# A change to a kernel

A Trainium2 kernel in raw Bass. Each change is traced through the code before it is run; then its result is given, and at the end why.

## The inputs

From the reference program:

~~~python
D_MODEL = 1024
BATCH = 1
SEQ = 256
DEPTH = 2
N_MIXERS = 2
SB_HEADS = 16
SB_HEAD_DIM = D_MODEL // SB_HEADS
SB_BLOCK = 128
RET_HEADS = 4
RET_QK_DIM = D_MODEL // RET_HEADS
RET_V_DIM = 2 * D_MODEL // RET_HEADS
RET_CHUNK = 128
ROPE_BASE = 10000.0
MLP_HIDDEN = 4 * D_MODEL
RMS_EPS = 1e-6
GN_EPS = 1e-6
N_SB_LAYERS = (DEPTH + N_MIXERS - 1) // N_MIXERS
N_RET_LAYERS = DEPTH // N_MIXERS
F32 = jnp.float32
N_A_LAYERS = DEPTH // 2
N_B_LAYERS = DEPTH - N_A_LAYERS
EPS = 1e-6
NEG_INF = -1e30
ROPE_THETA = 10000.0
GLA_HEADS = 4
GLA_DK = D_MODEL // (2 * GLA_HEADS)
GLA_DV = D_MODEL // GLA_HEADS
GLA_GATE_RANK = 16
GLA_TAU = 16.0
GLA_CHUNK = 64
GLA_IN = 2 * GLA_HEADS * GLA_DK + 2 * GLA_HEADS * GLA_DV + GLA_GATE_RANK
NSA_HEADS = 16
NSA_KV_HEADS = 4
NSA_GROUP = NSA_HEADS // NSA_KV_HEADS
NSA_HEAD_DIM = D_MODEL // NSA_HEADS
CMP_BLOCK = 32
CMP_STRIDE = 16
CMP_HIDDEN = 4 * NSA_HEAD_DIM
SEL_BLOCK = 64
SEL_TOPK = 16
WINDOW = 512
NSA_QCHUNK = 32
FFN_DIM = 2816
def setup_inputs(seed=0):
    out = dict(first_inputs(seed))
    for name, value in second_inputs(seed + 1).items():
        if name != "x":
            out[name + "_2"] = value
    return out
def setup_inputs(seed=0):
    import zlib
    import numpy as np
    out = dict(_drawn_inputs(seed))
    spreads = {}
    factors = {'norm_ffn_2': 3.129,
     'gla_norm_2': 4.837,
     'kv_norm_2': 8.0,
     'cmp_pe_k_2': 64.0,
     'cmp_pe_v_2': 64.0,
     'ffn_conv_b_2': 3.095,
     'norm_final_2': 8.678}
    for name, (base, spread) in spreads.items():
        noise = np.random.default_rng([zlib.crc32(name.encode()), seed]).standard_normal(out[name].shape)
        drawn = base * np.exp(spread * noise) if base else spread * noise
        out[name] = __import__('jax').numpy.asarray(drawn.astype(out[name].dtype))
    for name, factor in factors.items():
        out[name] = (out[name] * factor).astype(out[name].dtype)
    return out
~~~

## The kernel

This version passes the check below. Parts that the changes do not touch are left out, as marked.

~~~python
import numpy as np
import concourse.bass as bass
from concourse import mybir
F32 = mybir.dt.float32
F32R = mybir.dt.float32r
I32 = mybir.dt.int32
ALU = mybir.AluOpType
ACT = mybir.ActivationFunctionType
AX = mybir.AxisListType
T = 256
D = 1024
P = 128
TT = T // P
KT = D // P
# ... lines 15 to 21 left out
MLP_C = 4 * D // 512
FFN_TILES = 2816 // P
FFN_C = FFN_TILES // 2
CMP = 16
# ... lines 26 to 44 left out
C_CADD = C_CAUSAL + 384
# ... lines 46 to 48 left out
G_SB = 0
G_MLP = (16, 80)
# ... lines 51 to 56 left out
def build(nc, ws, small, narrow, tables, decay, rows, x_in, out):
    from contextlib import ExitStack
    ctx = ExitStack()
    with ctx:
        def sb(name, shape, dt=F32):
            return ctx.enter_context(nc.sbuf_tensor(name, shape, dt))
        def sem(name):
            return ctx.enter_context(nc.semaphore(name))
# ... lines 65 to 71 stand in the diff
        tab = sb("tab", [P, TAB])
        rowg = sb("rowg", [P, D])
        stat = sb("stat", [P, 96])
        power = sb("power", [P, 16])
        ones = sb("ones", [P, P])
        arena = sb("arena", [P, ARENA])
        ps = ctx.enter_context(nc.psum_tensor("ps", [P, 8, 512], F32))
# ... lines 79 to 83 left out
        def region(at, *dims):
            n = int(np.prod(dims))
            assert at + n <= ARENA, (at, n)
            v = arena[:, at:at + n]
            if len(dims) == 2:
                v = v.rearrange("p (a b) -> p a b", b=dims[1])
            if len(dims) == 3:
                v = v.rearrange("p (a b c) -> p a b c", b=dims[1], c=dims[2])
            return v
        xs = region(0, TT, D)
        out_junk = region(8192, TT, D)
        rt_scale, scale = region(12288, T), region(17024, T)
        narrow_raw = region(8192, N_TOTAL)
# ... lines 97 to 102 stand in the diff
        sb_left = region(9216, 2, 384)
        sb_a = [region(9984 + 768 * s, 2, 384) for s in range(2)]
        sb_at = [region(11520 + 768 * s, 2, 384) for s in range(2)]
        rt_q, rt_k = region(0, KT, T), region(2048, KT, T)
# ... lines 107 to 140 left out
        ns_q, ns_qr = region(10496, KT, T), region(12544, KT, T)
        ns_t2 = [region(14592, 2, T), region(15616, 2, T)]
        ns_gt, ns_pre = region(15104, T), region(15104, 2, T)
        ns_h = region(15616, 4, 2, 64)
        ns_kc = region(16128, NSA_KV, 2 * CMP)
        ns_hv = region(16256, 2, 2, P)
# ... lines 147 to 153 stand in the diff
        loaded, rest_loaded, narrow_in = sem("small_loaded"), sem("small_rest_loaded"), sem("narrow_loaded")
        x_loaded = [[sem(f"x_loaded{t}{c}") for c in range(2)] for t in range(TT)]
        quarter_done = sem("quarter_of_stage_done")
# ... lines 157 to 159 left out
        done = sem("piece_done")
# ... lines 161 to 164 left out
        scale_done, scale_ready = sem("token_scale_spread"), sem("token_scale_ready")
        gains_ready, ones_ready = sem("gains_ready"), sem("ones_ready")
        xT_hi, xT_lo = sem("xT_hi"), sem("xT_lo")
        h_ready = sem("h_ready")
        pow_ready = sem("power_ready")
        act_step, dve_step = sem("act_step"), sem("dve_step")
# ... lines 171 to 176 stand in the diff
        def plus(n, turn, each):
            return n if turn is None else turn * each + n
        class Hidden:
# ... lines 180 to 182 left out
            def up(self, c):
                return self.g0 + 2 * c + self.dn * max(c - self.ahead, 0)
# ... lines 185 to 195 left out
        mlp_h = [Hidden(g, MLP_C, 2, 1, 2, 1) for g in G_MLP]
# ... lines 197 to 199 left out
        SCALE_OF = {0: 0, 2: 1, 5: 2, 6: 3, 7: 4, 8: 5}
# ... lines 201 to 282 left out
        nsa_pT = sem("nsa_pT")
        nsa_pT_copied = sem("nsa_pT_copied")
# ... lines 285 to 293 stand in the diff
            def x_half(t, c):
                v = slice(c * 512, (c + 1) * 512)
                sp.dma_start(h[:, t, v], x_in[t * P:(t + 1) * P, v]).then_inc(x_loaded[t][c], 16)
            def stream(q, turn=None):
                if turn is not None or q >= RAW:
                    sp.wait_ge(lo_ready, plus(q - RAW + 1, turn, RAW))
                g, c = q // 2, (q % 2) * HALF
                src = ws[g][:, c:c + HALF] if turn is None else \
# ... lines 302 to 324 left out
        def _(pool):
# ... lines 326 to 343 left out
            for u in range(8):
                dst = rt_q if u < 4 else rt_k
# ... lines 346 to 349 left out
                gp.tensor_tensor(v[:, 1, :], b[:, 0:T], a[:, T:2 * T], ALU.add).then_inc(ret_qk, 1)
# ... lines 351 to 422 left out
        def _(pe):
            mm = nc.tensor.matmul
# ... lines 425 to 427 left out
            def turn_over(n, t, base=4, part=range(KT)):
                for k in part:
                    if n == 0 and k % 4 == 0:
                        pe.wait_ge(x_loaded[t][k // 4], 16)
                    elif n not in (0, "7b") and k % 4 == 0:
                        pe.wait_ge(h_ready, H_AT[4 if n == 5 else n] - 3 + 2 * t + k // 4)
                    if t == 1 and k % 2 == 0:
                        pe.wait_ge(xT_lo, xt_at(n, 0, k // 2))
                    r = nc.tensor.transpose(ps[:, base + k // 2, t * T + (k % 2) * P:t * T + (k % 2 + 1) * P],
                                            h[:, t, k * P:(k + 1) * P], ident)
                    if k % 2 == 1:
                        r.then_inc(xt_done, 1)
            lower, upper = range(KT // 2), range(KT // 2, KT)
            def x_tiles(n, k, t=1):
                if k % 2 == 0:
                    pe.wait_ge(xT_lo, xt_at(n, t, k // 2))
            def spread(n, b=2):
                if n == 5:
                    pe.wait_ge(fold_ready, 1)
                else:
                    pe.wait_ge(rstd_ready, 2 * n + 2)
                for t in range(TT):
                    v = (rfold if n == 5 else rstd)[:, t:t + 1].broadcast_to([P, P])
                    r = nc.tensor.transpose(ps[:, b, t * P:(t + 1) * P], v, ident)
                r.then_inc(scale_done, 1)
            def split(g, e):
                pe.wait_ge(lo_ready, 2 * g + e + 1)
            def mm3(o, lh, ll, rh, rl, start, stop):
                mm(o, lh, rh, start=start, stop=False, skip_group_check=True)
                mm(o, lh, rl, start=False, stop=False, skip_group_check=True)
                return mm(o, ll, rh, start=False, stop=stop, skip_group_check=True)
            def transposed(g, b, first=None, mid=None, src=(x_hi, x_lo)):
                s = g % RING
                for j in range(2):
                    if j == 1 and mid is not None:
                        mid()
                    for k in range(KT):
                        if j == 0 and k % 4 == 0:
                            split(g, k // 4)
                        if first is not None and j == 0:
                            x_tiles(first, k)
                        c = k * 256 + j * P
# ... lines 470 to 489 stand in the diff
                    s = (g + e) % RING
                    for t in range(TT):
                        if e == 0 and waits[t] is not None:
                            pe.wait_ge(*waits[t])
                        for k in range(4):
                            if t == 0 and k % 2 == 0:
                                split(g + e, k // 2)
                            x = 4 * e + k
                            if first is not None:
                                x_tiles(first, x, t)
# ... lines 500 to 504 left out
                        if t == 1:
                            r.then_inc(done, 1)
                        if then is not None and (e, t) in then:
                            then[e, t]()
            def add(g, tiles, t, k, first, last, src=(y_hi, y_lo)):
# ... lines 510 to 514 left out
            def accumulate(g, tiles, first, mid=None, src=(y_hi, y_lo)):
# ... lines 516 to 521 left out
                r.then_inc(done, 1)
            def close(pieces, n, waits=(None, None), src=(y_hi, y_lo)):
                for i, (g, tiles) in enumerate(pieces):
                    for k in range(2):
                        split(g, k)
                        if waits[k] is not None:
# ... lines 528 to 530 left out
                for c in range(2):
                    for i, (g, tiles) in enumerate(pieces):
                        end = i == len(pieces) - 1
                        for k in range(2):
                            at = k * D + c * 512
# ... lines 536 to 540 left out
                            if c == 1 and k == 1:
                                r.then_inc(done, 1)
                            if n is None:
                                continue
                            if len(pieces) == 1:
                                if c == 0 and k == 1:
                                    turn_over(n, 0)
                                if c == 1 and k == 0:
                                    turn_over(n, 1, part=lower)
                            elif i == 0 and k == 1:
                                if c == 0:
                                    turn_over(n, 0)
                                else:
                                    turn_over(n, 1, part=lower)
# ... lines 555 to 568 stand in the diff
                    pe.wait_ge(ready, at + 2 * c + 2)
                    if c == 0 and n in SCALE_OF:
                        pe.wait_ge(scale_ready, SCALE_OF[n] + 1)
                    pieces = [(st.down(c_) + i, st.tiles(c_)[2 * i:2 * i + 2])
                              for c_ in range(c if c < st.chunks - 1 else st.chunks - st.closing, c + 1)
                              for i in range(st.dn)]
                    if c == st.chunks - 1:
                        close(pieces, following)
                    else:
                        for i, (g, tiles) in enumerate(pieces):
                            accumulate(g, tiles, c == 0 and i == 0)
                st.run(up, down)
# ... lines 581 to 590 left out
            turn_over(0, 0, part=lower)
            for _ in range(12):
                mm(ps[:, 3, 0:P], ones[:, :], ones[:, :], start=True, stop=True, skip_group_check=True)
            def sb_first(g, banks):
                def quarter(t, q):
                    for x in (2 * q, 2 * q + 1):
                        s, k = (g + q // 2) % RING, x % 4
                        x_tiles(0, x, t)
                        r = mm3(ps[:, banks[t], :], x_hi[:, x, t * P:(t + 1) * P], x_lo[:, x, t * P:(t + 1) * P],
# ... lines 600 to 615 stand in the diff
                quarter(1, 3).then_inc(done, 1)
            def sb_z_(p):
                pe.wait_ge(sb_qk, 2 * (p // 2) + 2)
                if p >= 2:
                    pe.wait_ge(sb_out_copied, p - 1)
                for i in range(2):
                    b, o = 4 + 2 * (p % 2) + i, 64 * i
                    mm(ps[:, b, 0:P], sb_q[o:o + 64, p, 0:P], sb_k[o:o + 64, p, 0:P], start=True, stop=True,
                       skip_group_check=True)
                    r = mm(ps[:, b, P:384], sb_q[o:o + 64, p, P:T], sb_k[o:o + 64, p, :], start=False, stop=True,
                           skip_group_check=True)
# ... lines 627 to 634 left out
            def sb_av(p):
                pe.wait_ge(sb_turned_in, p + 1)
                pe.wait_ge(sb_v_in, 2 if p < 4 else 4)
                for i in range(2):
                    c, a = (2 * p + i) * 64, sb_at[p % 2][:, i, :]
                    o0, o1 = (ps[64 * i:64 * i + 64, 4 + 2 * (p % 2) + t, 384:512] for t in range(TT))
                    mm(o0, sb_v[:, 0, c:c + 64], a[:, 0:P], start=True, stop=True, skip_group_check=True)
                    mm(o1, sb_v[:, 0, c:c + 64], a[:, P:T], start=True, stop=False, skip_group_check=True)
                    r = mm(o1, sb_v[:, 1, c:c + 64], a[:, T:384], start=False, stop=True, skip_group_check=True)
                r.then_inc(sb_out, 1)
            def sb_next(p):
                if p + 1 < 6:
# ... lines 647 to 655 stand in the diff
            transposed(G_SB + 5, 1)
            sb_next(0)
            transposed(G_SB + 6, 2, mid=lambda: sb_av(0))
            sb_next(1)
            transposed(G_SB + 7, 3, mid=lambda: sb_av(1))
# ... lines 661 to 663 left out
            natural(G_SB + 8, (0, 1), ((sb_qk, 3), (sb_qk, 4)),
# ... lines 665 to 677 left out
            for t in range(TT):
                for k in range(2):
                    if t == 0:
                        split(G_SB + 14, k)
                    pe.wait_ge(sb_out_copied, 6)
                    r = add(G_SB + 14, (4, 5), t, k, False, False)
                if t == 0:
                    sb_av(6)
                    sb_turn(7)
# ... lines 687 to 693 stand in the diff
                if u >= 4:
                    pe.wait_ge(ret_freed, u - 3)
                transposed(G_RET + 2 + u, 4 + u % 4)
            def ret_score():
                for hd in range(RET_HEADS):
                    for k in range(2):
                        mm(ps[:, hd, 0:T], rt_k[:, 2 * hd + k, 0:P], rt_q[:, 2 * hd + k, :], start=k == 0, stop=k == 1)
                    for k in range(2):
                        r = mm(ps[:, hd, T:384], rt_k[:, 2 * hd + k, P:T], rt_q[:, 2 * hd + k, P:T],
# ... lines 703 to 733 left out
            accumulate(G_RET + 25, (2, 3), False, mid=lambda: ret_turn(2))
            accumulate(G_RET + 26, (4, 5), False)
            accumulate(G_RET + 27, (6, 7), False, mid=lambda: ret_turn(3))
            pe.wait_ge(ret_yT_lo, 6)
            accumulate(G_RET + 28, (0, 1), False)
# ... lines 739 to 745 stand in the diff
                    for j in range(2):
                        c = S_ALPHA + (2 * i + j) * P
                        r = mm(ps[:, (7, 4)[i], j * T:(j + 1) * T], sm[0:16, c:c + P], gl_low, start=True, stop=True,
                               skip_group_check=True)
                    r.then_inc(gla_small_proj, 1)
            def gla_level_(p, l):
# ... lines 752 to 758 left out
                elif p == 0:
                    pe.wait_ge(scale_ready, SCALE_OF[5] + 1)
                else:
                    pe.wait_ge(gla_alpha, 2)
                for i in range(2):
                    hd = 2 * p + i
                    for t in range(TT):
                        at = 2 * i + t
# ... lines 767 to 779 left out
            def gla_out(p):
# ... lines 781 to 783 left out
                for i in range(2):
                    hd = 2 * p + i
                    for t in range(TT):
# ... lines 787 to 790 left out
                        r = mm(o, gl_a[:, hd, t * P:(t + 1) * P], v[:, t, :], start=t == 0, stop=True,
                               skip_group_check=True)
# ... lines 793 to 840 left out
            pe.wait_ge(scale_ready, SCALE_OF[7] + 1)
# ... lines 842 to 847 left out
            def ns_swap(i):
# ... lines 849 to 853 left out
                mm(ps[:, b, :], swap, src, start=True, stop=True).then_inc(nsa_swapped, 1)
            def ns_first(i, e):
# ... lines 856 to 864 left out
                r.then_inc(done, 1)
# ... lines 866 to 883 left out
            def ns_cmp_qk(c):
# ... lines 885 to 888 left out
                for t in range(TT):
                    for j in range(4):
                        pr, at = 4 * c + j, j * 2 * CMP
# ... lines 892 to 900 left out
            def ns_qk(it):
                pr, br = it // 2, it % 2
# ... lines 903 to 909 left out
                pe.wait_ge(nsa_roped, pr // 2 + 1)
# ... lines 911 to 930 left out
            def ns_pv(pr):
                pe.wait_ge(nsa_pT_copied, max(2 * pr + 2, 4))
                pe.wait_ge(nsa_pT_copied2, max(2 * pr + 2, 4))
                pe.wait_ge(nsa_cmp_pT_copied, pr // 4 + 1)
                if pr:
                    pe.wait_ge(nsa_oT_lo, pr)
# ... lines 937 to 949 left out
            def ns_fill():
# ... lines 951 to 959 left out
                if n % 4 == 3:
                    r.then_inc(done, 1)
# ... lines 962 to 1017 left out
        def _(act):
# ... lines 1019 to 1025 left out
            def sumsq(n):
                for t in range(TT):
                    if n > 0:
                        act.wait_ge(h_ready, H_AT[n] - (2 if n != 5 else 1) * (1 - t))
                    A(xs[:, t, :], h[:, t, :], ACT.Square, accum_out=ssq[:, t:t + 1]).then_inc(ss_ready, 1)
            def hi_half(q):
                c = (q % 2) * HALF
                act.wait_ge(weights_in[q % RAW], 16 * (q // RAW + 1))
                A(w_hi[:, q // 2 % RING, c:c + HALF], ring[:, q % RAW, :], ACT.Copy).then_inc(hi_ready, 1)
            def hi(g):
                hi_half(2 * g)
                hi_half(2 * g + 1)
            def refill(g):
                if g + RING < G_END:
                    act.wait_ge(done, g + 1)
# ... lines 1041 to 1044 left out
            def tiles(n, t, dst=x_hi, base=4, part=range(4)):
                for b in part:
                    act.wait_ge(xt_done, xt_at(n, t, b))
                    for k in (2 * b, 2 * b + 1):
                        r = A(dst[:, k, t * P:(t + 1) * P], ps[:, base + b, t * T + (k % 2) * P:t * T + (k % 2 + 1) * P],
                              ACT.Copy, scale=gain(n, k))
                    r.then_inc(xT_hi, 1)
            def norm(n, *late):
                tiles(n, 0)
                tiles(n, 1)
                for g in late[:-1]:
                    refill(g)
                sumsq(4 if n == 5 else n)
# ... lines 1058 to 1069 stand in the diff
                        act.wait_ge(narrow_in, 16)
# ... lines 1071 to 1084 stand in the diff
                    if c < st.chunks - st.closing:
                        for i in range(st.dn):
# ... lines 1087 to 1093 stand in the diff
                def par(u, j):
                    c = S_CONV + n * FFN_TILES * 8 + 8 * u + j
                    return sm[:, c:c + 1]
                def product_hi(u):
                    act.wait_ge(pr, at + u + 1)
# ... lines 1099 to 1105 stand in the diff
                        r.then_inc(base, 1)
                        if u:
                            product_hi(u - 1)
                        refill(st.up(c) + u % 2)
                        act.wait_ge(conv_done, at + u + 1)
                        A(silu[:, u % 2, :], conv[:, u % 2, 0, :], ACT.Silu).then_inc(sl, 1)
                    if u == units - 1:
                        product_hi(u)
                def down(c):
                    if c < st.chunks - st.closing:
# ... lines 1116 to 1120 left out
            tiles(0, 0, part=(0, 1))
            hi_half(0)
            hi_half(1)
            tiles(0, 1, part=(0, 1))
            tiles(0, 0, part=(2, 3))
            hi_half(2)
            tiles(0, 1, part=(2, 3))
            hi_half(3)
# ... lines 1129 to 1136 stand in the diff
            act.wait_ge(rstd_ready, 2)
            for t in range(TT):
                evac(t, G_SB + 1, sb_v[:, t, 0:512], sb_v_in, scale=rstd[:, t:t + 1])
            act.wait_ge(scale_done, 1)
            A(scale, ps[:, 4, 0:T], ACT.Copy).then_inc(scale_ready, 1)
            for g in range(1, 4):
                refill(G_SB + g)
            def pair_banks(p):
                return ps[:, 4 + 2 * (p % 2):6 + 2 * (p % 2), 0:384]
            def sb_sigmoids(p):
                act.wait_ge(sb_z, p + 1)
                A(sb_keep[p % 2], pair_banks(p), ACT.Sigmoid, scale=-1.0).then_inc(sb_kept, 1)
                A(sb_sig[p % 2], pair_banks(p), ACT.Sigmoid).then_inc(sb_taken, 1)
            def sb_copy(p):
                act.wait_ge(sb_turned, p + 1)
                A(sb_at[p % 2], pair_banks(p), ACT.Copy).then_inc(sb_turned_in, 1)
            def sb_hi(p):
                act.wait_ge(sb_out, p + 1)
                A(y_hi[:, p, :].rearrange("p (t q) -> p t q", q=P), ps[:, 4 + 2 * (p % 2):6 + 2 * (p % 2), 384:512],
                  ACT.Copy).then_inc(sb_out_hi, 1)
# ... lines 1157 to 1191 left out
            def ret_scale(hd):
                act.wait_ge(ret_rstd, hd + 1)
                for t in range(TT):
                    v = rt_g[:, t, hd * 512:(hd + 1) * 512]
                    A(v, v, ACT.Copy, scale=rs8[:, 2 * hd + t:2 * hd + t + 1]).then_inc(ret_y, 1)
            def ret_turned(hd):
                for j in range(2):
                    g = 2 * hd + j
                    act.wait_ge(ret_transposed, g + 1)
                    if g >= 4:
                        act.wait_ge(done, G_RET + 24 + g - 4 + 1)
# ... lines 1203 to 1244 left out
            A(gl_x[:, :, :], gl_x[:, :, :], ACT.Exp, scale=-1.0 / 16.0).then_inc(gla_decay, 1)
# ... lines 1246 to 1255 left out
            def gla_across_(p):
                act.wait_ge(gla_level[p], 9)
                A(gl_across[:, 2 * p:2 * p + 2, :], ps[:, gl_bank[p][0], 0:T].rearrange("p (a t) -> p a t", t=P),
                  ACT.Copy).then_inc(gla_across_in, 1)
# ... lines 1260 to 1305 left out
            def ns_inner_(i):
                act.wait_ge(done, G_NSA + 9 + 2 * i)
                A(ns_pre[0:60, i, :], ps[0:60, 2 + i, 0:256], ACT.Copy).then_inc(nsa_inner_hidden, 1)
            def ns_gelu_square():
                for i in range(2):
                    act.wait_ge(nsa_hidden, i + 1)
                    x = ps[:, 2 + i, 256:384].rearrange("p (c n) -> p c n", n=64)[:, :, 0:60]
                    A(ns_h[:, i, :, 0:60], x, ACT.Square).then_inc(nsa_square, 1)
            def ns_gelu_tanh():
                for i in range(2):
                    act.wait_ge(nsa_inner, i + 1)
                    A(ns_h[:, i, :, 0:60], ns_h[:, i, :, 0:60], ACT.Tanh, scale=0.7978845608028654).then_inc(nsa_tanh, 1)
# ... lines 1318 to 1327 left out
            def ns_cmp_copy(c):
                act.wait_ge(nsa_cmp_pT, c + 1)
                A(ns_cp[:, 2 * c:2 * c + 2, :], ns_cmp_at, ACT.Copy).then_inc(nsa_cmp_pT_copied, 1)
# ... lines 1331 to 1338 left out
            def ns_copy(it):
# ... lines 1340 to 1342 left out
                A(ns_p[it % 4][:, 0, :], ps[:, 6, 0:384], ACT.Copy).then_inc(nsa_pT_copied, 1)
            def ns_hi(pr):
                act.wait_ge(nsa_o, pr + 1)
                A(x_hi[:, pr, :].rearrange("p (t n) -> p t n", n=P), ns_o, ACT.Copy).then_inc(nsa_oT_hi, 1)
# ... lines 1347 to 1360 left out
            for i in range(2):
                act.wait_ge(nsa_blocks_f32, i + 1)
                A(ns_xh[:, i, :, :], ns_x[:, i, :, :], ACT.Copy).then_inc(nsa_blocks_hi, 1)
# ... lines 1364 to 1370 left out
            A(ns_gate[:, :, :], ps[:, 1, T:T + 128].rearrange("p (t n) -> p t n", n=64)[:, :, 0:48],
              ACT.Copy).then_inc(nsa_gate_in, 1)
# ... lines 1373 to 1411 left out
            def out_square(t, c):
                act.wait_ge(h_ready, H_AT[9] - 3 + 2 * t + c)
                v = slice(c * 512, (c + 1) * 512)
                A(out_junk[:, t, v], h[:, t, v], ACT.Square, accum_out=ss8[:, 2 * t + c:2 * t + c + 1]).then_inc(ss_ready, 1)
            def out_scale(t):
# ... lines 1417 to 1419 left out
                A(v, v, ACT.Copy, scale=rstd[:, t:t + 1]).then_inc(xs_ready[0], 1)
# ... lines 1421 to 1427 left out
        def _(dve):
# ... lines 1429 to 1434 left out
            def mean_square(n, t):
                dve.wait_ge(ss_ready, 2 * n + t + 1)
                V.tensor_scalar(msq[:, t:t + 1], ssq[:, t:t + 1], 1.0 / D, EPS, ALU.mult, ALU.add).then_inc(ms_ready, 1)
# ... lines 1438 to 1442 left out
            def lo(g):
                lo_half(2 * g)
                lo_half(2 * g + 1)
# ... lines 1446 to 1477 left out
            def scaled(dst, src, sc, by=1.0):
                return V.scalar_tensor_tensor(dst, src.rearrange("p (a t) -> p a t", t=T), by,
                                              sc.unsqueeze(1).broadcast_to([P, 2, T]), ALU.mult, ALU.mult)
            def y_pair(i, b, ready):
                V.tensor_tensor(y_lo[:, i:i + 2, :], ps[:, b, :].rearrange("p (a t) -> p a t", t=T),
                                y_hi[:, i:i + 2, :].bitcast(F32), ALU.subtract).then_inc(ready, 1)
            def natural_norm(n, row, dst, ready):
                dve.wait_ge(row_in, 16 * (row + 1))
                dve.wait_ge(rstd_ready, 2 * n)
                for t in range(TT):
# ... lines 1488 to 1490 left out
                    V.scalar_tensor_tensor(dst[:, t, :], h[:, t, :], rstd[:, t:t + 1], rowg[:, :],
                                           ALU.mult, ALU.mult).then_inc(ready, 1)
            def residual_part(n, g, t, c):
                if t == 0 or c == 0:
                    dve.wait_ge(quarter_done, 2 * residuals[0] - 1 + t)
                else:
                    dve.wait_ge(done, g + 1)
# ... lines 1498 to 1503 left out
            def residual(n, g, following, early=False):
# ... lines 1505 to 1511 left out
                    residual_part(n, g, 1, 0)
                tiles(following, 1, part=(0, 1))
# ... lines 1514 to 1520 stand in the diff
                        dve.wait_ge(rest_loaded, 16)
# ... lines 1522 to 1532 stand in the diff
                        refill(st.up(c) + u % 2)
                def down(c):
                    if c < st.chunks - st.closing:
                        for i in range(st.dn):
# ... lines 1537 to 1543 stand in the diff
                def par(u, j):
                    c = S_CONV + n * FFN_TILES * 8 + 8 * u + j
                    return sm[:, c:c + 1]
# ... lines 1547 to 1551 left out
                def product(u):
                    dve.wait_ge(sl, at + u + 1)
                    V.tensor_tensor(prod[:, u % 2, :], silu[:, u % 2, :], conv[:, u % 2, 1, :], ALU.mult).then_inc(pr, 1)
                def product_lo(u):
                    dve.wait_ge(pr, at + u + 1)
                    dve.wait_ge(hh, at + u + 1)
                    i = st.tiles(u // 2)[u % 2]
                    V.tensor_tensor(y_lo[:, i, :], prod[:, u % 2, :], y_hi[:, i, :].bitcast(F32), ALU.subtract)\
                     .then_inc(ready, 1)
# ... lines 1561 to 1574 stand in the diff
                            V.scalar_tensor_tensor(v, conv_in[:, u % 2, e, 0:T - 1], par(u, 2 + e), v,
                                                   ALU.mult, ALU.add).then_inc(tap, 1)
                        dve.wait_ge(tap, 2 * (at + u) + 2)
                        for e in range(2):
                            v = conv[:, u % 2, e, 2:T]
                            r = V.scalar_tensor_tensor(v, conv_in[:, u % 2, e, 0:T - 2], par(u, e), v,
                                                       ALU.mult, ALU.add)
                        r.then_inc(conv_done, 1)
                    if u == units - 1:
                        product(u)
                        product_lo(u)
# ... lines 1586 to 1588 left out
                dve.wait_ge(scale_ready, SCALE_OF[6 if n == 0 else 8] + 1)
# ... lines 1590 to 1593 left out
            V.tensor_tensor(v, v, sm[:, S_GAIN + (GAINS - 1) * KT:S_GAIN + GAINS * KT], ALU.mult).then_inc(gains_ready, 1)
# ... lines 1595 to 1597 left out
            tiles(0, 0, part=(0, 1))
            lo_half(0)
            lo_half(1)
            tiles(0, 1, part=(0, 1))
            tiles(0, 0, part=(2, 3))
# ... lines 1603 to 1610 stand in the diff
                dve.wait_ge(done, G_SB + g + 1)
                u = j // 2
                scaled((sb_k if j % 2 else sb_q)[:, 2 * u:2 * u + 2, :], ps[:, b, :], scale, 1.0 if j % 2 else 0.125)\
                    .then_inc(sb_qk, 1)
            dead = tab[:, C_DEAD:C_DEAD + 384][:, ::-1].unsqueeze(1).broadcast_to([P, 2, 384])
# ... lines 1616 to 1627 left out
            def out_copy(p):
                dve.wait_ge(sb_out_hi, p + 1)
                V.tensor_tensor(y_lo[:, p, :].rearrange("p (t q) -> p t q", q=P),
                                ps[:, 4 + 2 * (p % 2):6 + 2 * (p % 2), 384:512],
                                y_hi[:, p, :].bitcast(F32).rearrange("p (t q) -> p t q", q=P),
# ... lines 1633 to 1642 stand in the diff
            sb_unit(2)
            refill(G_SB + 4)
            sb_unit(3)
            for p in range(6):
# ... lines 1647 to 1649 left out
                refill(G_SB + 5 + p)
# ... lines 1651 to 1667 left out
            dve.wait_ge(scale_ready, SCALE_OF[2] + 1)
# ... lines 1669 to 1672 left out
            for u in range(8):
                dve.wait_ge(done, G_RET + 2 + u + 1)
# ... lines 1675 to 1728 left out
            dve.wait_ge(scale_ready, SCALE_OF[5] + 1)
            dve.wait_ge(gla_small_proj, 1)
            V.tensor_tensor(gl_low, ps[0:16, 4, 0:T], scale[0:16, :], ALU.mult).then_inc(gla_low_in, 1)
            def gla_unit(u):
                dve.wait_ge(done, G_GLA + 2 + u + 1)
# ... lines 1734 to 1753 left out
            def gla_copy(p, l):
# ... lines 1755 to 1758 left out
                dst, src = gl_a[:, 2 * p:2 * p + 2, :].rearrange("p a (t n) -> p (a t) n", n=P), ps[:, gl_bank[p][l % 2], :]
                if l == 0:
                    m, src = m.unsqueeze(1).broadcast_to([P, 4, P]), src.rearrange("p (a n) -> p a n", n=P)
                else:
# ... lines 1763 to 1765 left out
                    dst = dst.rearrange("p a (b c m) -> p a b c m", c=2, m=h_)[:, :, :, 1, :]
                    src = src[:, 0:T].rearrange("p (a b m) -> p a b m", b=64 // h_, m=h_)
                V.copy_predicated(dst, m, src).then_inc(gla_copied[p], 1)
# ... lines 1769 to 1839 left out
            dve.wait_ge(scale_ready, SCALE_OF[7] + 1)
            def ns_unit(u):
                dve.wait_ge(done, G_NSA + 2 + u + 1)
                scaled(ns_kvs[:, u, :, :] if u < 2 else ns_k[:, u - 2, :, :], ps[:, 4 + u, :], scale).then_inc(nsa_kv, 1)
            def ns_queries(u):
                dve.wait_ge(done, G_NSA + (7 if u == 0 else 11 + u))
                scaled(ns_q[:, 2 * u:2 * u + 2, :], ps[:, u % 2, :], scale, 0.125).then_inc(nsa_q_in, 1)
# ... lines 1847 to 1853 left out
            def ns_rope(u):
# ... lines 1855 to 1858 left out
                V.tensor_tensor(v, v, ns_t2[0], ALU.add).then_inc(nsa_roped, 1)
# ... lines 1860 to 1866 left out
            def ns_gelu():
# ... lines 1868 to 1877 left out
                for g in range(2):
                    for c in range(2):
                        src = ns_h[:, 3, c, :].rearrange("p (a n) -> p a n", n=CMP)[:, 2 * g:2 * g + 2, :]
                        dst = ns_hv[:, g, c, :].rearrange("p (a b n) -> p a b n", b=4, n=CMP)
                        r = V.tensor_copy(dst, src.unsqueeze(2).broadcast_to([P, 2, 4, CMP]))
                r.then_inc(nsa_gelu, 1)
            def ns_cmp_values():
                dve.wait_ge(nsa_cmp_kv, 2)
                dve.wait_ge(nsa_kd, 2)
                for g in range(2):
                    V.tensor_tensor(ns_vbd[:, g, :, :],
                                    ps[:, 3, 384 + g * 64:384 + (g + 1) * 64].unsqueeze(1).broadcast_to([P, 8, 64]),
                                    tab[:, C_BD:C_BD + 8].unsqueeze(2).broadcast_to([P, 8, 64]), ALU.mult).then_inc(nsa_vbd, 1)
# ... lines 1891 to 1893 left out
            def ns_cmp_scores(c):
                s, m, _ = ns_cmp(c)
                dve.wait_ge(nsa_cmp_scores, c + 1)
                add = tab[:, C_CADD:C_CADD + TT * CMP].rearrange("p (t n) -> p t n", n=CMP)
                V.tensor_tensor(s, ns_cmp_at.rearrange("p t (h n) -> p t h n", n=CMP),
                                add.unsqueeze(2).broadcast_to([P, TT, 8, CMP]), ALU.add).then_inc(nsa_cmp_scores_copied, 1)
                dve.wait_ge(nsa_cmp_scores_copied, c + 1)
                link(V.tensor_reduce(m, s, AX.X, ALU.max))
                V.tensor_tensor(s, s, m.unsqueeze(3).broadcast_to([P, TT, 8, CMP]), ALU.subtract).then_inc(nsa_cmp_shifted, 1)
            def ns_cmp_p(c):
# ... lines 1904 to 1910 left out
                V.tensor_tensor(s, s, l.unsqueeze(3).broadcast_to([P, TT, 8, CMP]), ALU.mult).then_inc(nsa_cmp_p, 1)
# ... lines 1912 to 1924 left out
            def ns_coef(it):
# ... lines 1926 to 1930 left out
                pr, br = it // 2, it % 2
# ... lines 1932 to 1935 left out
            def ns_lo(pr):
                dve.wait_ge(nsa_oT_hi, pr + 1)
# ... lines 1938 to 1970 left out
            V.tensor_tensor(ns_gt[0:48, :], ps[0:48, 1, 0:T], scale[0:48, :], ALU.mult).then_inc(nsa_gate_scaled, 1)
# ... lines 1972 to 2033 left out
            def out_mean_square(t, c):
# ... lines 2035 to 2038 left out
                else:
                    V.scalar_tensor_tensor(m, s, 1.0 / D, m, ALU.mult, ALU.add).then_inc(ms_ready, 1)
# ... lines 2041 to 2067 left out
    for at in (0, T):
# ... lines 2069 to 2100 left out
def kernel(**inputs):
# ... lines 2102 to 2112 left out
    def hidden(up, down, chunks, dn, ahead):
        for c in range(chunks + ahead):
            if c < chunks:
                for ix in up(c):
                    cols(*ix)
            if c >= ahead:
                for i in range(dn):
                    rows_(down, 256 * (dn * (c - ahead) + i))
    def mlp(n):
# ... lines 2122 to 2128 left out
    def mixer(w, n_cols, n_both, out, first=0):
# ... lines 2130 to 2205 left out
~~~

## The check

Each version is built for the chip and then run in the instruction-level simulator with its race detector on. The run must end, and the outputs must be finite and agree with the reference within bounds. A version can fail by a data race, a semaphore race, a deadlock, NaN or inf, wrong values, a read of memory that it has not written, or a refusal by the build. The simulator fills memory that was never written with NaN and refuses most reads of bytes that still belong to an earlier tile.

## Change 1, to the kernel above

~~~diff
--- before.py
+++ after.py
@@ -65,7 +65,8 @@
         ring = sb("ring", [P, RAW, HALF])
         w_hi, w_lo = sb("w_hi", [P, RING, PIECE], F32R), sb("w_lo", [P, RING, PIECE], F32R)
         h = sb("h", [P, TT, D])
-        x_hi, x_lo = sb("x_hi", [P, KT, T], F32R), sb("x_lo", [P, KT, T], F32R)
+        x_both = sb("x_both", [P, KT, 2, T], F32R)
+        x_hi, x_lo = x_both[:, :, 0, :], x_both[:, :, 1, :]
         y_hi, y_lo = sb("y_hi", [P, KT, T], F32R), sb("y_lo", [P, KT, T], F32R)
         n_hi, n_lo = sb("n_hi", [P, N_TOTAL], F32R), sb("n_lo", [P, N_TOTAL], F32R)
         sm = sb("sm", [P, S_TOTAL])
@@ -97,6 +98,7 @@
         relu, square = region(2048, 2, 512), region(5120, 2, 512)
         conv, conv_in = region(3072, 2, 2, T), region(6144, 2, 2, T)
         silu, prod = region(4096, 2, T), region(4608, 2, T)
+        conv_small = region(2048, 2, 2, T)
         sb_q, sb_k, sb_v = region(0, KT, T), region(2048, KT, T), region(4096, TT, D)
         sb_keep = [region(6144 + 768 * s, 2, 384) for s in range(2)]
         sb_sig = [region(7680 + 768 * s, 2, 384) for s in range(2)]
@@ -147,7 +149,8 @@
         ns_gate = region(16768, TT, 48)
         ns_m, ns_l, ns_f = (region(16864 + 8 * j, 2, 2, 2) for j in range(3))
         ns_cm, ns_cl = region(16896, TT, 16), region(16928, TT, 16)
-        ns_xhf, ns_xlf = (x[:, :, :].rearrange("p a t -> p (a t)") for x in (x_hi, x_lo))
+        ns_xf = x_both[:, :, :, :].rearrange("p a b t -> p (a b t)")
+        ns_xhf, ns_xlf = ns_xf[:, 0:KT * T], ns_xf[:, KT * T:2 * KT * T]
         ns_xh, ns_xl = (x[:, 0:1920].rearrange("p (i l n) -> p i l n", i=2, n=60) for x in (ns_xhf, ns_xlf))
         ns_cmp_at = ps[:, 4:6, 384:512]
         ns_o = ps[:, 6:8, 384:512]
@@ -171,6 +174,8 @@
         stored = sem("stored")
         def bank(u):
             return u if u < 2 else 4 + u % 4
+        def pair_bank(u):
+            return 2 * u if u < 2 else 4 + 2 * (u % 2)
         def xt_at(n, t, b):
             at = ((1, 2, 5, 6), (3, 4, 7, 8))[t][b] if n == 0 else 4 * t + b + 1
             return 8 * XT_OF[n] + at
@@ -285,9 +290,9 @@
         nsa_o = sem("nsa_o")
         nsa_oT_hi = sem("nsa_oT_hi")
         nsa_oT_lo = sem("nsa_oT_lo")
-        mlp_s = [(sem(f"mlp{i}_freed"), sem(f"mlp{i}_hidden"), sem(f"mlp{i}_hi"), sem(f"mlp{i}_square")) for i in range(2)]
+        mlp_s = (sem("mlp_freed"), sem("mlp_hidden"), sem("mlp_hi"), sem("mlp_square"), sem("mlp_small"))
         ffn_s = (sem("ffn_freed"), sem("ffn_hidden"), sem("ffn_base"), sem("ffn_tap"), sem("ffn_conv"),
-                 sem("ffn_silu"), sem("ffn_product"), sem("ffn_hi"))
+                 sem("ffn_silu"), sem("ffn_product"), sem("ffn_hi"), sem("ffn_small"), sem("ffn_scaled"))
         block = ctx.enter_context(nc.Block())
         @block.sync
         def _(sp):
@@ -470,20 +475,23 @@
                         r = mm3(ps[:, b, j * T:(j + 1) * T], w_hi[:, s, c:c + P], w_lo[:, s, c:c + P],
                                 src[0][:, k, :], src[1][:, k, :], k == 0, k == KT - 1)
                 r.then_inc(done, 1)
-            def first_unit(g, b, n):
+            def wide(g, b, first=None, mid=None):
                 s = g % RING
-                for e in range(2):
-                    for j in range(2):
-                        if j == 0:
-                            split(g, e)
-                        for k in (lower, upper)[e]:
-                            if j == 0:
-                                x_tiles(n, k)
-                            c = k * 256 + j * P
-                            r = mm3(ps[:, b, j * T:(j + 1) * T], w_hi[:, s, c:c + P], w_lo[:, s, c:c + P],
-                                    x_hi[:, k, :], x_lo[:, k, :], (j, k) == (0, 0), k == KT - 1)
-                        if (e, j) == (0, 0):
-                            turn_over(n, 1, part=upper)
+                for part, j in [(e, j) for e in range(2) for j in range(2)] if first is not None else [(None, 0), (None, 1)]:
+                    if j == 1 and mid is not None:
+                        mid()
+                    for k in range(KT) if part is None else (lower, upper)[part]:
+                        if j == 0 and k % 4 == 0:
+                            split(g, k // 4)
+                        if j == 0 and first is not None:
+                            x_tiles(first, k)
+                        c = k * 256 + j * P
+                        mm(ps[:, b + j, :], w_hi[:, s, c:c + P], x_both[:, k, :, :], start=k == 0, stop=False,
+                           skip_group_check=True)
+                        r = mm(ps[:, b + j, T:2 * T], w_lo[:, s, c:c + P], x_hi[:, k, :], start=False, stop=k == KT - 1,
+                               skip_group_check=True)
+                    if (part, j) == (0, 0):
+                        turn_over(first, 1, part=upper)
                 r.then_inc(done, 1)
             def natural(g, banks, waits=(None, None), first=None, then=None):
                 for e in range(2):
@@ -555,14 +563,12 @@
             def hidden(n, st, freed, ready, following, at=0):
                 def up(c):
                     for u in (2 * c, 2 * c + 1):
-                        if u >= 6:
-                            pe.wait_ge(freed, at + u - 3)
-                        if u == 0:
-                            first_unit(st.up(c), bank(u), n)
-                        else:
-                            transposed(st.up(c) + u % 2, bank(u))
-                        if u == 0 and n in SCALE_OF:
-                            spread(n)
+                        if u >= 4:
+                            pe.wait_ge(freed, at + u - 1)
+                        if u == 3 and n in SCALE_OF:
+                            pe.wait_ge(scale_ready, SCALE_OF[n] + 1)
+                        wide(st.up(c) + u % 2, pair_bank(u), first=n if u == 0 else None,
+                             mid=(lambda: spread(n, 6)) if u == 1 and n in SCALE_OF else None)
                 def down(c):
                     if st.chunks - st.closing <= c < st.chunks - 1:
                         return
@@ -600,16 +606,17 @@
                                 w_hi[:, s, k * 512:(k + 1) * 512], w_lo[:, s, k * 512:(k + 1) * 512],
                                 x == 0, x == KT - 1)
                     return r
-                for q in range(2):
-                    split(g, q)
-                    quarter(0, q)
+                split(g, 0)
+                quarter(0, 0)
                 turn_over(0, 1, part=lower)
+                split(g, 1)
+                quarter(0, 1)
                 turn_over(0, 0, part=upper)
                 quarter(1, 0)
                 quarter(1, 1).then_inc(done, 1)
+                turn_over(0, 1, part=upper)
                 split(g + 1, 0)
                 quarter(0, 2)
-                turn_over(0, 1, part=upper)
                 quarter(1, 2)
                 split(g + 1, 1)
                 quarter(0, 3)
@@ -647,9 +654,8 @@
                     sb_z_(p + 1)
                 sb_turn(p)
             sb_first(G_SB, (0, 1))
-            spread(0, 4)
             transposed(G_SB + 2, 2)
-            transposed(G_SB + 3, 3)
+            transposed(G_SB + 3, 3, mid=lambda: spread(0, 4))
             pe.wait_ge(sb_v_in, 1)
             transposed(G_SB + 4, 0, mid=lambda: sb_z_(0))
             pe.wait_ge(sb_v_in, 2)
@@ -687,7 +693,7 @@
             r.then_inc(done, 1)
             sb_av(7)
             close([(G_SB + 15, (6, 7))], 1, ((sb_out_copied, 7), (sb_out_copied, 8)))
-            hidden(1, mlp_h[0], mlp_s[0][0], mlp_s[0][1], 2)
+            hidden(1, mlp_h[0], mlp_s[0], mlp_s[1], 2)
             natural(G_RET, (0, 1), first=2)
             spread(2)
             for u in range(8):
@@ -739,7 +745,7 @@
             accumulate(G_RET + 29, (2, 3), False)
             pe.wait_ge(ret_yT_lo, 8)
             close([(G_RET + 30, (4, 5)), (G_RET + 31, (6, 7))], 3)
-            hidden(3, mlp_h[1], mlp_s[1][0], mlp_s[1][1], 5)
+            hidden(3, mlp_h[1], mlp_s[0], mlp_s[1], 5, 2 * MLP_C)
             def gla_logits():
                 pe.wait_ge(gla_low_in, 1)
                 for i in range(2):
@@ -1058,12 +1064,13 @@
                 refill(late[-1])
             def spread(n, dst):
                 act.wait_ge(scale_done, SCALE_OF[n] + 1)
-                A(dst, ps[:, 2, 0:T], ACT.Copy).then_inc(scale_ready, 1)
+                A(dst, ps[:, 6 if n in (6, 8) else 2, 0:T], ACT.Copy).then_inc(scale_ready, 1)
             def evac(b, g, dst, freed, func=ACT.Copy, scale=1.0):
                 act.wait_ge(done, g + 1)
                 A(dst, ps[:, b, :], func, scale=scale).then_inc(freed, 1)
             def mlp(n):
-                freed, ready, hh, sq = mlp_s[n]
+                freed, ready, hh, sq, low = mlp_s
+                at = n * 2 * MLP_C
                 st = mlp_h[n]
                 def up(c):
                     if (n, c) == (0, 4):
@@ -1071,14 +1078,15 @@
                         act.wait_ge(rest_loaded, 16)
                         A(n_hi[:, :], narrow_raw, ACT.Copy).then_inc(n_ready, 1)
                     for u in (2 * c, 2 * c + 1):
-                        g = st.up(c) + u % 2
+                        g, b = st.up(c) + u % 2, pair_bank(u)
                         act.wait_ge(done, g + 1)
                         if u >= 2:
-                            act.wait_ge(ready, u - 1)
-                        A(relu[:, u % 2, :], ps[:, bank(u), :], ACT.Relu).then_inc(freed, 1)
-                        act.wait_ge(freed, u + 1)
+                            act.wait_ge(sq, at + u - 1)
+                        A(relu[:, u % 2, :].rearrange("p (a t) -> p a t", t=T), ps[:, b:b + 2, T:2 * T], ACT.Copy)\
+                            .then_inc(low, 1)
+                        act.wait_ge(sq, at + u + 1)
                         i = st.tiles(c)[2 * (u % 2)]
-                        A(y_hi[:, i:i + 2, :], relu[:, u % 2, :].rearrange("p (a t) -> p a t", t=T), ACT.Square)\
+                        A(y_hi[:, i:i + 2, :], square[:, u % 2, :].rearrange("p (a t) -> p a t", t=T), ACT.Copy)\
                             .then_inc(hh, 1)
                         refill(g)
                 def down(c):
@@ -1087,7 +1095,7 @@
                             refill(st.down(c) + i)
                 st.run(up, down)
             def ffn(n):
-                freed, ready, base, tap, conv_done, sl, pr, hh = ffn_s
+                freed, ready, base, tap, conv_done, sl, pr, hh, low, scaled_in = ffn_s
                 at = n * FFN_TILES
                 st = ffn_h[n]
                 units = 2 * st.chunks
@@ -1099,7 +1107,12 @@
                     A(y_hi[:, st.tiles(u // 2)[u % 2], :], prod[:, u % 2, :], ACT.Copy).then_inc(hh, 1)
                 def up(c):
                     for u in (2 * c, 2 * c + 1):
-                        act.wait_ge(freed, at + u + 1)
+                        act.wait_ge(done, st.up(c) + u % 2 + 1)
+                        if u >= 2:
+                            act.wait_ge(freed, at + u - 1)
+                        b = pair_bank(u)
+                        A(conv_small[:, u % 2, :, :], ps[:, b:b + 2, T:2 * T], ACT.Copy).then_inc(low, 1)
+                        act.wait_ge(scaled_in, at + u + 1)
                         for e in range(2):
                             r = A(conv[:, u % 2, e, :], conv_in[:, u % 2, e, :], ACT.Identity,
                                   scale=par(u, 4 + e), bias=par(u, 6 + e))
@@ -1129,8 +1142,8 @@
             for t in range(TT):
                 for c in range(2):
                     act.wait_ge(x_loaded[t][c], 16)
+            hi(2)
             sumsq(0)
-            hi(2)
             act.dma_start(tab[:, 0:384], tables[0][:, 0:384]).then_inc(tab_in, 16)
             hi(3)
             refill(G_SB)
@@ -1514,7 +1527,8 @@
                 residual_part(n, g, 1, 1)
                 tiles(following, 1, part=(2, 3))
             def mlp(n):
-                freed, ready, hh, sq = mlp_s[n]
+                freed, ready, hh, sq, low = mlp_s
+                at = n * 2 * MLP_C
                 st = mlp_h[n]
                 def up(c):
                     if (n, c) == (0, 4):
@@ -1522,11 +1536,14 @@
                         dve.wait_ge(n_ready, 1)
                         V.tensor_tensor(n_lo[:, :], narrow_raw, n_hi[:, :].bitcast(F32), ALU.subtract).then_inc(n_ready, 1)
                     for u in (2 * c, 2 * c + 1):
-                        dve.wait_ge(freed, u + 1)
-                        v = relu[:, u % 2, :]
-                        V.tensor_tensor(square[:, u % 2, :], v, v, ALU.mult).then_inc(sq, 1)
-                        dve.wait_ge(sq, u + 1)
-                        dve.wait_ge(hh, u + 1)
+                        dve.wait_ge(low, at + u + 1)
+                        v, b = relu[:, u % 2, :], pair_bank(u)
+                        o = v.rearrange("p (a t) -> p a t", t=T)
+                        V.tensor_tensor(o, ps[:, b:b + 2, 0:T], o, ALU.add).then_inc(freed, 1)
+                        dve.wait_ge(freed, at + u + 1)
+                        V.scalar_tensor_tensor(square[:, u % 2, :], v, 0.0, v, ALU.max, ALU.mult).then_inc(sq, 1)
+                        dve.wait_ge(sq, at + u + 1)
+                        dve.wait_ge(hh, at + u + 1)
                         i = st.tiles(c)[2 * (u % 2)]
                         V.tensor_tensor(y_lo[:, i:i + 2, :], square[:, u % 2, :].rearrange("p (a t) -> p a t", t=T),
                                         y_hi[:, i:i + 2, :].bitcast(F32), ALU.subtract).then_inc(ready, 1)
@@ -1537,7 +1554,7 @@
                             refill(st.down(c) + i)
                 st.run(up, down)
             def ffn(n):
-                freed, ready, base, tap, conv_done, sl, pr, hh = ffn_s
+                freed, ready, base, tap, conv_done, sl, pr, hh, low, scaled_in = ffn_s
                 at = n * FFN_TILES
                 st = ffn_h[n]
                 units = 2 * st.chunks
@@ -1561,14 +1578,17 @@
                 def up(c):
                     for u in (2 * c, 2 * c + 1):
                         g = st.up(c) + u % 2
-                        dve.wait_ge(done, g + 1)
-                        scaled(conv_in[:, u % 2, :, :], ps[:, bank(u), :], scale).then_inc(freed, 1)
+                        dve.wait_ge(low, at + u + 1)
+                        b, v = pair_bank(u), conv_in[:, u % 2, :, :]
+                        V.tensor_tensor(v, ps[:, b:b + 2, 0:T], conv_small[:, u % 2, :, :], ALU.add).then_inc(freed, 1)
+                        dve.wait_ge(freed, at + u + 1)
+                        V.tensor_tensor(v, v, scale.unsqueeze(1).broadcast_to([P, 2, T]), ALU.mult).then_inc(scaled_in, 1)
                         if u:
                             product(u - 1)
                         refill_behind(g)
                         if u:
                             product_lo(u - 1)
-                        dve.wait_ge(freed, at + u + 1)
+                        dve.wait_ge(scaled_in, at + u + 1)
                         dve.wait_ge(base, at + u + 1)
                         for e in range(2):
                             v = conv[:, u % 2, e, 1:T]
@@ -1603,8 +1623,8 @@
             lo_half(2)
             tiles(0, 1, part=(2, 3))
             lo_half(3)
+            lo(2)
             fold(0)
-            lo(2)
             lo(3)
             def sb_unit(j):
                 g, b = ((2, 2), (3, 3), (4, 0), (5, 1), (6, 2), (7, 3), (10, 2), (11, 4))[j]
@@ -1633,10 +1653,10 @@
                                 ALU.subtract).then_inc(sb_out_copied, 1)
             refill(G_SB)
             dve.wait_ge(scale_ready, SCALE_OF[0] + 1)
+            sb_unit(0)
             refill(G_SB + 1)
-            sb_unit(0)
+            sb_unit(1)
             refill(G_SB + 2)
-            sb_unit(1)
             refill(G_SB + 3)
             dve.wait_ge(tab_in, 16)
             sb_weigh(0)
~~~

### Trace

1. Hunks in order.
   - SBUF: `x_both` [P, KT, 2, T] replaces `x_hi` and `x_lo`, which become views of it.
   - Arena: `conv_small` at 2048..3071.
   - `ns_xhf`/`ns_xlf` become the two halves of flat `x_both`.
   - `pair_bank(u)`: 0, 2, then 4, 6, 4, 6.
   - Semaphores: one `mlp_s` of five, `ffn_s` of ten.
   - PE: `first_unit` becomes `wide`, with banks b and b+1; `hidden` uses it, and `spread(n, 6)` moves into unit 1.
   - PE, first layer: `sb_first` is reordered and `spread(0, 4)` moves into piece 3. Both MLP `hidden` calls change.
   - ACT: bank 6 for n 6 and 8; new copies with `low` in `mlp` and `ffn`; `hi(2)` before `sumsq(0)`.
   - DVE: adds the two PSUM parts, squares or scales, and reorders `lo(2)`, `sb_unit` and `refill`.

2. Layout of `x_both`. Row k holds 256 hi columns, then 256 lo columns. `x_hi[:, k, :]` is the first 256 and `x_lo[:, k, :]` the second. The size is 8·2·256 = 4096 words, equal to the two old tensors. Writers keep their names, and the moving operand `x_both[:, k, :, :]` is 512 contiguous words, equal to the 512-column limit of one bank. In `wide`, every row k is awaited through `x_tiles`, that is `xT_lo` for t=1. Do hi bytes also exist then? The retained tiles chain makes lo from hi, but its body is left out; old `first_unit` read both behind this same wait, and the writers' names are unchanged.

3. Arithmetic of `wide`. For j=0, k=0 the first matmul has `start=True`, writes all 512 columns and sets their bits. The second, `start=False` on T:2T, adds w_lo·x_hi to w_hi·x_lo. At k=7 columns 0:T hold hi·hi and T:2T hold both cross terms, the same three products as `mm3`. Columns 0:T never receive `stop=True`. Does that lose data? The Trainium skill's PSUM page says `last_mm` behaves as 0x0, and `skip_group_check=True` is given. In the first unit the order is (0,0), (0,1), (1,0), (1,1). Each j has its own bank, and `start=k == 0` fires only in part 0, so no partial sum is lost.

4. Banks on entry. Unit 0 writes bank 0 in (0,0), then `turn_over(first, 1, part=upper)` waits `H_AT[n]`, all four residual quarters, before bank 1 is touched. Bank 0 was written at this point by the old unit too, after the lower `turn_over` had waited three quarters. Banks 2 and 3 start in unit 1, after all quarters. Can the transposes meet unit 0? They go to banks 6 and 7. The question closes.

5. `spread(n, 6)` in unit 1. Bank 6 held transposes of rows 4 and 5. Unit 0 has already passed `x_tiles(first, 6)`, the last `xT_lo` of the norm, so bank 6 is drained. `mid` runs at j=1, after both `split` calls of piece 1. ACT then reads `ps[:, 6, 0:T]` because n is 6 or 8. Unit 2 takes banks 4 and 5; unit 3 takes 6 and 7 behind `scale_ready`. ACT's spread needs no `low`, and PE needs `freed` only from u=4. Unit 1's weights come from refills of earlier pieces, so no cycle appears.

6. Later banks. Unit 4 reuses 4 and 5 and waits `freed >= at + 3`: units 0, 1, 2 freed. Unit 5 waits at+4, unit 15 waits at+14, which covers unit 13. `freed` comes from DVE's add, itself behind `low`, so both ACT's read of T:2T and DVE's read of 0:T precede the rewrite. ACT and DVE never read one bank together. Units 0 and 1 hold banks 0..3; `down` for c=0 waits `ready` at+2, past both reads. At the close, `ready` of the last unit covers the last reads of banks 4..7.

7. MLP slots, at = 0 then 16.
   - u=0: ACT copies to `relu[0]`, `low` 1; DVE adds in place, `freed` 1, waits it, then (v max 0)·v into `square[0]`, `sq` 1; ACT copies to `y_hi`, `hh` 1; DVE subtracts.
   - u=2: ACT waits `sq >= 1`, so `relu[0]` has been read. DVE's write of `square[0]` follows its own wait `hh >= 2`.
   - u=15 waits `sq` at+14.
   
   The second MLP begins at count 16: PE gets `2 * MLP_C`, and both engines use `n * 2 * MLP_C` = 16. Is the shared semaphore ambiguous? Every wait carries `at`, each semaphore has one incrementing engine, and the counts rise by one per unit. The max folded into the square equals the square of the ReLU. The DVE add has one PSUM input, which is legal.

8. FFN slots. ACT at u=2 waits `freed` at+1, so `conv_small[0]` has been added. DVE writes `conv_in[u%2]`; unit u-2's base read was covered by its `base` wait. `freed` is awaited before the in-place multiply, and `scaled_in` before ACT's Identity and the taps. Can ACT overwrite `conv` before `product(u-2)` reads it? That product is issued in DVE unit u-1, ahead of `scaled_in` of u, the same place as the old `freed`. `scale` has been awaited at the start of DVE's `ffn`. `conv_small` ends at 3072 where `conv` starts. Older tenants of 2048..3071 are partly left out; `done` of unit 0 follows the earlier matmuls and the residual chain.

9. NSA overlay. `ns_xh` now covers flat 0..1919 (rows 0..3, hi and lo), `ns_xl` 2048..3967 (rows 4..7). The pair are disjoint. ACT now writes old lo bytes and DVE old hi bytes. Is one half overwritten before PE finished with it? Each product piece reads both hi and lo, so a wait on its `done` frees all, and DVE's lo follows `nsa_blocks_hi`. The first guard itself is left out. Later `x_hi[:, pr, :]` is written behind `nsa_o`, after PE's block matmuls.

10. First layer. Transposes still count 1,2 (t0 lower), 3,4 (t1 lower), 5,6 (t0 upper), 7,8 (t1 upper), as `xt_at` has it. `turn_over(0, 1, lower)` waits `xT_lo` 1 and 2, produced before DVE needs anything further. The upper one waits 5 and 6, before `split(g + 1, 0)`; DVE makes them before `lo_half(2)`. `spread(0, 4)` waits only `rstd_ready`; piece 3 is among the four initially converted, and its `split` calls come at j=0. ACT's `scale_done` wait follows `hi(3)`. `sb_unit(0)` waits done 3 and `sb_unit(1)` done 4; PE reaches both with no later refill. Piece 4 uses `refill(G_SB)`, issued before them. `sb_z_(0)` waits `sb_qk` 2, which lies behind `scale_ready`, so bank 4 is free.

11. Moving `hi(2)` ahead of `sumsq(0)` and `lo(2)` ahead of `fold(0)` keeps the conversion order 0, 1, 2, 3. `hi(2)` needs raw halves 4 and 5, which need at most earlier `lo_half` calls. No wait points back.

12. Weighing. No fault was found. The riskiest new accesses are bank 6 under `spread(n, 6)`, closed by `pe.wait_ge(scale_ready, SCALE_OF[n] + 1)` at u=3, and the changed NSA overlay, whose first guard is unseen. The residual risk is a builder objection to the 512-column operand's shape or an unseen overlap in the arena. The forecast is a pass.

Verdict before the run: it passes the check (chance of passing: 80 in 100).

### Result

The version passed the check. It also gave the right result on a Trainium2 chip.

## Why change 1 passed

A near version failed with a data race:

~~~text
PsumBankConflict: PSUM bank conflict (core 0): PE WRITE(ps) and the earlier Activation READ(ps) both use PSUM bank 6, partitions 0-31, and nothing orders them: the earlier instruction is Activation instruction #548 and engine PE is only synchronized with Activation instructions through #546.
Prior Instruction I-9739 : ACT Activation wait:S[token_scale_spread]>=4 out=[dt.float32@arena_set+17024:[[17408, 128], [1, 256]]] in=[dt.float32@ps_set+3072:[[4096, 128], [1, 256]], 0, 1, 0] func=ActivationFunctionType.Copy  update:S[token_scale_ready]++1
[cut]
~~~

From that version to this one:

~~~diff
--- before.py
+++ after.py
@@ -566,4 +566,6 @@
                         if u >= 4:
                             pe.wait_ge(freed, at + u - 1)
+                        if u == 3 and n in SCALE_OF:
+                            pe.wait_ge(scale_ready, SCALE_OF[n] + 1)
                         wide(st.up(c) + u % 2, pair_bank(u), first=n if u == 0 else None,
                              mid=(lambda: spread(n, 6)) if u == 1 and n in SCALE_OF else None)
~~~

The easiest place to break was PSUM bank 6, once `spread` moved to `mid=(lambda: spread(n, 6))` in unit 1. PE transposes the token scale into `ps[:, 6, 0:T]`, and ACT copies it out with `A(dst, ps[:, 6 if n in (6, 8) else 2, 0:T], ACT.Copy)`. Two units later `pair_bank(3)` is 4 + 2 = 6, so unit 3 writes banks 6 and 7. `pe.wait_ge(freed, at + u - 1)` starts only at u = 4.

At u = 3, `pe.wait_ge(scale_ready, SCALE_OF[n] + 1)` makes PE wait for ACT's copy. The near version lacks exactly those two lines. Its message names the copy: `token_scale_spread>=4` is `SCALE_OF[6] + 1`, the input at 3072 is 6·512, the output is `arena` 17024, which is `scale`, and the update is `token_scale_ready`. The conflicting PE write is likely unit 3's first matmul.

In the kernel before the change, the scale sat in bank 2, outside `bank(u)`, and `down(0)` took the same `scale_ready` wait before its pieces. That wait remains, but the message shows it comes too late for unit 3.

The rule, that a bank and quadrant shared by two engines must be ordered, comes from the message and from the Trainium skill's PSUM page, which calls a collision a hardware error.

The trace in hindsight. The forecast was right. Step 5 decided it: unit 3 takes banks 6 and 7 "behind `scale_ready`", while `freed` serves only from u = 4. Step 12 named bank 6 under `spread(n, 6)`, closed by that line, as one of its two riskiest accesses, and the near version's run confirms that the line is needed.

Some steps leaned on left-out lines: the hi-to-lo chain in step 2, the older tenants of 2048..3071 in step 8, the first guard of the overlay in step 9, and the ring sizes behind the refills in steps 10 and 11. The passed check settles the doubts of step 12 for the simulator: the builder takes the 512-column operand and no arena overlap is reported. The chip run gave the right result as well.

To carry over. When a small PSUM result moves into a bank that a rotation of units also uses, find the first unit that writes that bank and check that it waits for the reader of the result, since the rotation's own wait may start only later.
